# A change to a kernel

A Trainium2 kernel in Tile. Each change is traced through the code before it is run; then its result is given, and at the end why.

## The inputs

From the reference program:

~~~python
D_MODEL = 1024
BATCH = 1
SEQ = 512
DEPTH = 2
CTX_LEN = 256
GRID_W = 64
FOURIER_WIDTH = D_MODEL // 4
N_FOURIER_HEADS = 4
FOURIER_HEAD_DIM = FOURIER_WIDTH // N_FOURIER_HEADS
V_HEAD_DIM = 64
QK_NOPE_DIM = 64
QK_ROPE_DIM = 32
QK_HEAD_DIM = QK_NOPE_DIM + QK_ROPE_DIM
N_MLA_HEADS = (D_MODEL - FOURIER_WIDTH) // V_HEAD_DIM
MLA_WIDTH = N_MLA_HEADS * V_HEAD_DIM
Q_LORA_RANK = 384
KV_LORA_RANK = 128
MIX_WIDTH = FOURIER_WIDTH + MLA_WIDTH
IN_PROJ_WIDTH = FOURIER_WIDTH + Q_LORA_RANK + KV_LORA_RANK + QK_ROPE_DIM
D_FF = 2816
CONV_WIDTH = 3
ROPE_THETA = 10000.0
NORM_EPS = 1e-6
Q_BLOCK = 128
SOFTMAX_SCALE = QK_HEAD_DIM ** -0.5
N_MOD = 6
kernel_name = "hybrid_fourier_mla_convffn_dit"
_drawn_inputs = setup_inputs
def setup_inputs(seed: int = 0) -> dict:
    key = jax.random.key(seed)
    ks = jax.random.split(key, 24)
    f32 = jnp.float32
    def nrm(k, shape, scale):
        return jax.random.normal(k, shape, f32) * scale
    def gain(k, shape):
        return 1.0 + 0.02 * jax.random.normal(k, shape, f32)
    L, D = DEPTH, D_MODEL
    return {
        "x": jax.random.normal(ks[0], (BATCH, SEQ, D), f32),
        "c": jax.random.normal(ks[1], (BATCH, D), f32),
        "ctx": jax.random.normal(ks[2], (BATCH, CTX_LEN, D), f32),
        "c_ctx": jax.random.normal(ks[3], (D,), f32),
        "w_ada": nrm(ks[4], (L, D, N_MOD * D), 0.5 * D ** -0.5),
        "b_ada": nrm(ks[5], (L, N_MOD * D), 0.02),
        "g_mix": gain(ks[6], (L, D)),
        "w_in": nrm(ks[7], (L, D, IN_PROJ_WIDTH), D ** -0.5),
        "w_fourier": nrm(ks[8], (L, FOURIER_WIDTH, FOURIER_WIDTH), FOURIER_WIDTH ** -0.5),
        "b_fourier": nrm(ks[9], (L, FOURIER_WIDTH), 0.02),
        "g_q_a": gain(ks[10], (L, Q_LORA_RANK)),
        "w_q_b": nrm(ks[11], (L, Q_LORA_RANK, N_MLA_HEADS * QK_HEAD_DIM), Q_LORA_RANK ** -0.5),
        "g_kv_a": gain(ks[12], (L, KV_LORA_RANK)),
        "w_kv_b": nrm(ks[13], (L, KV_LORA_RANK, N_MLA_HEADS * (QK_NOPE_DIM + V_HEAD_DIM)), KV_LORA_RANK ** -0.5),
        "w_out": nrm(ks[14], (L, MIX_WIDTH, D), MIX_WIDTH ** -0.5),
        "g_ffn": gain(ks[15], (L, D)),
        "w_up": nrm(ks[16], (L, D, 2 * D_FF), D ** -0.5),
        "w_dw": nrm(ks[17], (L, CONV_WIDTH, 2 * D_FF), CONV_WIDTH ** -0.5),
        "b_dw": nrm(ks[18], (L, 2 * D_FF), 0.02),
        "w_down": nrm(ks[19], (L, D_FF, D), D_FF ** -0.5),
        "g_final": gain(ks[20], (D,)),
    }
def setup_inputs(seed=0):
    import zlib
    import numpy as np
    out = dict(_drawn_inputs(seed))
    spreads = {}
    factors = {'ctx': 4.223,
     'g_mix': 8.0,
     'b_fourier': 8.0,
     'g_q_a': 8.0,
     'g_kv_a': 8.0,
     'g_ffn': 6.201,
     'b_dw': 6.966,
     'g_final': 2.95}
    for name, (base, spread) in spreads.items():
        noise = np.random.default_rng([zlib.crc32(name.encode()), seed]).standard_normal(out[name].shape)
        drawn = base * np.exp(spread * noise) if base else spread * noise
        out[name] = __import__('jax').numpy.asarray(drawn.astype(out[name].dtype))
    for name, factor in factors.items():
        out[name] = (out[name] * factor).astype(out[name].dtype)
    return out
~~~

## The kernel

This version passes the check below. Parts that the changes do not touch are left out, as marked.

~~~python
from contextlib import ExitStack
import numpy as np
import concourse.bass as bass
from concourse import mybir
from concourse.masks import make_identity
F32 = mybir.dt.float32
F32R = mybir.dt.float32r
AF = mybir.ActivationFunctionType
ALU = mybir.AluOpType
AX = mybir.AxisListType
DRAM = bass.MemoryType.DRAM
PSUM = bass.MemoryType.PSUM
P = 128
D = 1024
KD = D // P
NL, NC, NT = 512, 256, 768
DEPTH = 2
GRID_W = 64
FW = 256
HD = 64
ROPE = 32
QK = 96
NH = 12
NPAIR = NH // 2
QR = 384
D_FF = 2816
NFF = D_FF // P
EPS = 1e-6
SM_SCALE = float(QK ** -0.5)
THETA = 10000.0
LAT = (0, NL)
CTX = (NL, NT)
FULL = (0, NT)
V_BADA, V_GMIX, V_GFFN, V_GQ, V_GKV, V_BF = 0, 48, 56, 64, 67, 68
NVEC = 70
V_DW, V_BDW, NDW = 0, 132, 176
NF = 258
NFC = 130
def f(ap):
    return ap.bitcast(F32)
def bc(ap, n):
    return ap.unsqueeze(len(ap.shape)).to_broadcast(list(ap.shape) + [n])
class Emit:
    def __init__(self, ctx, tc, A):
        self.tc, self.nc, self.A = tc, tc.nc, A
        nc = self.nc
        e = ctx.enter_context
        self.cp = e(tc.tile_pool(name="cp", bufs=1))
        self.sb = e(tc.tile_pool(name="sb", bufs=1))
        self.ps = e(tc.tile_pool(name="ps", bufs=1, space=PSUM))
        self.dr = e(tc.tile_pool(name="dr", bufs=1, space=DRAM))
        self.uid = 0
    NB = 2
    def nm(self, s):
        self.uid += 1
        return f"{s}_{self.uid}"
    SLOTS = {"H": 16, "x": 8, "q": 8, "k": 8, "v": 6, "p": 9, "qs": 2, "wr": 3, "wh": 4, "wl": 4}
    def t(self, tag, dt=F32, shape=None):
        return self.sb.tile(shape or [P, NT], dt, name=self.nm(tag), tag=tag, bufs=self.SLOTS[tag])
    def big(self):
        return self.ps.tile([P, 1024], F32, name=self.nm("big"), tag="big", bufs=2)
    def sm(self):
        return self.ps.tile([P, 512], F32, name=self.nm("sm"), tag="sm", bufs=4)
    def weight(self, src, nk, m=P, heng="act", leng="dve", tags=("wh", "wl")):
        nc = self.nc
        raw = self.t("wr", F32, [P, nk, m])
        nc.sync.dma_start(out=raw, in_=src)
        step = max(1, 512 // m)
        parts = []
        for i, k0 in enumerate(range(0, nk, step)):
            k1 = min(nk, k0 + step)
            wh = self.t(tags[0], F32R, [P, k1 - k0, m])
            wl = self.t(tags[1], F32R, [P, k1 - k0, m])
            pick = lambda e: e if isinstance(e, str) else e[i % len(e)]
            self.split(wh, wl, raw[:, k0:k1, :], pick(heng), pick(leng))
            parts.append((wh, wl))
        return [(parts[k // step][0][:, k % step, :], parts[k // step][1][:, k % step, :]) for k in range(nk)]
    def split(self, h, l, x, heng="act", leng="dve"):
        nc = self.nc
        if heng == "act":
            nc.scalar.copy(out=h, in_=x)
        elif heng == "dve":
            nc.vector.tensor_copy(out=h, in_=x)
        else:
            nc.gpsimd.tensor_scalar(out=h, in0=x, scalar1=1.0, scalar2=1.0, op0=ALU.mult, op1=ALU.mult)
        eng = nc.vector if leng == "dve" else nc.gpsimd
        eng.tensor_tensor(out=l, in0=x, in1=f(h), op=ALU.subtract)
    def mm3(self, out, w, x, start, stop):
        mm = self.nc.tensor.matmul
        (wh, wl), (xh, xl) = w, x
        mm(out, wh, xh, start=start, stop=False)
        mm(out, wh, xl, start=False, stop=False)
        mm(out, wl, xh, start=False, stop=stop)
    def consts(self):
        nc, A = self.nc, self.A
        cp = self.cp
        self.cc = cp.tile([P, KD, 2], F32, name="cc")
        nc.sync.dma_start(out=self.cc, in_=A["c2"])
        self.sc = cp.tile([P, KD, 32], F32, name="sc")
        nc.vector.memset(self.sc, 0.0)
        nc.scalar.activation(out=self.sc[:, :, 0:2], in_=self.cc, func=AF.Silu)
        self.vec = []
        self.mod = []
        self.A1 = []
        self.A2 = []
        self.gq = []
        for l in range(DEPTH):
            self.vec.append(cp.tile([P, NVEC], F32, name=f"vec{l}"))
            self.mod.append(cp.tile([P, 48, 2], F32, name=f"mod{l}"))
            self.A1.append(cp.tile([P, KD, 2], F32, name=f"a1_{l}"))
            self.A2.append(cp.tile([P, KD, 2], F32, name=f"a2_{l}"))
            self.gq.append(cp.tile([P, 3], F32, name=f"gq{l}"))
        nc.sync.dma_start(out=self.vec[0], in_=A["vec"][0])
        self.ident = cp.tile([P, P], F32, name="ident")
        make_identity(nc, self.ident)
        self.ones = cp.tile([P, P], F32, name="ones")
        nc.vector.memset(self.ones, 1.0)
    def late_consts(self):
        nc, A, cp = self.nc, self.A, self.cp
        self.rope = cp.tile([P, 2, NL], F32, name="rope")
        self.tc.keep_in_program_order(nc.sync.dma_start(out=self.rope, in_=A["rope"]))
        nc.sync.dma_start(out=self.vec[1], in_=A["vec"][1])
        self.gfin = cp.tile([P, KD], F32, name="gfin")
        nc.sync.dma_start(out=self.gfin, in_=A["g_final"])
        for l in range(DEPTH):
            nc.vector.tensor_scalar(out=self.gq[l], in0=self.vec[l][:, V_GQ:V_GQ + 3], scalar1=SM_SCALE, scalar2=None, op0=ALU.mult)
    def ada(self, l, ch, tags):
        nc = self.nc
        ws = []
        for k in range(KD):
            w = self.t(tags[k % (len(tags) - 1)], F32, [P, 512])
            nc.sync.dma_start(out=w, in_=self.A["w_ada"][l, ch, k])
            ws.append(w)
        def run():
            acc = self.sm()
            for k in range(KD):
                g = k % 4
                nc.tensor.matmul(acc[32 * g:32 * g + 32, :], self.sc[:, k, :], ws[k], start=k < 4, stop=k >= 4)
            r = self.t(tags[-1], F32, [P, 512])
            nc.scalar.copy(out=r, in_=acc)
            return lambda: fin(r)
        def fin(r):
            tp = self.sm()
            for q in range(4):
                nc.tensor.transpose(out=tp[:, q * P:(q + 1) * P], in_=r[:, q * P:(q + 1) * P], identity=self.ident)
            c0 = 4 * ch
            m = self.mod[l][:, c0:c0 + 4, :]
            view = tp.rearrange("p (q j s) -> p q s j", q=4, j=4)[:, :, 0:2, :]
            nc.vector.tensor_reduce(out=m, in_=view, axis=AX.X, op=ALU.add)
# ... lines 150 to 157 left out
        return run
    def ada_rows(self):
        nc, A = self.nc, self.A
        cut = NT
        tiles = [(0, c) for c in range(40, 48)] + [(1, c) for c in range(48)]
        groups = [tiles[i:i + 3] for i in range(0, len(tiles), 3)]
        hold = {}
        def start():
            c0, c1, rest = (self.t("p") for _ in range(3))
            for s, c in enumerate((c0, c1)):
                nc.sync.dma_start(out=c, in_=A["c_row"][s:s + 1, :cut].to_broadcast([P, cut]))
                nc.sync.dma_start(out=rest[:, 256 * s:256 * s + 256], in_=A["c_row"][s:s + 1, cut:].to_broadcast([P, D - cut]))
            for c in (c0, c1, rest[:, :512]):
                nc.scalar.activation(out=c[:, :], in_=c[:, :], func=AF.Silu)
            hold["c"] = [(c0, rest[:, 0:256]), (c1, rest[:, 256:512])]
        def load(gi):
            n = len(groups[gi])
            ws = [self.t("p") for _ in range(n)]
            tail = self.t("p", F32, [P, 3, D - cut])
            nc.sync.dma_start(out=tail[:, :n, :], in_=A["w_ada_t"][gi, :, :n, cut:])
            for j in range(n):
                nc.sync.dma_start(out=ws[j], in_=A["w_ada_t"][gi, :, j, :cut])
            hold["w"] = [(ws[j], tail[:, j, :]) for j in range(n)]
        def dots(gi):
            n = len(groups[gi])
            part = self.sb.tile([P, 2, 3, 2], F32, name=self.nm("part"), tag="part", bufs=2)
            ws = hold.pop("w")
            junk = self.t("p")
            for j in range(n):
                l, c = groups[gi][j]
                for s in range(1 if l == 1 and c >= 16 else 2):
                    for q in range(2):
                        w = ws[j][q]
                        dot = nc.vector.scalar_tensor_tensor(out=junk[:, :w.shape[-1]], in0=w, scalar=1.0, in1=hold["c"][s][q], op0=ALU.mult, op1=ALU.mult, accum_out=part[:, q, j, s:s + 1])
                        self.tc.keep_in_program_order(dot)
            i = 0
            while i < n:
                l, c = groups[gi][i]
                both = not (l == 1 and c >= 16)
                m = len([g for g in groups[gi][i:] if g[0] == l and (not (l == 1 and g[1] >= 16)) == both])
                e = 2 if both else 1
                mod = self.mod[l][:, c:c + m, :e]
                nc.vector.tensor_tensor(out=mod, in0=part[:, 0, i:i + m, :e], in1=part[:, 1, i:i + m, :e], op=ALU.add)
                nc.vector.tensor_tensor(out=mod, in0=mod, in1=bc(self.vec[l][:, V_BADA + c:V_BADA + c + m], e), op=ALU.add)
                i += m
        def job(i):
            if i == 0:
                start()
            if i > 0:
                dots(i - 1)
            if i < len(groups):
                load(i)
            else:
                for a, c, v, e in ((self.A1[1], 8, V_GMIX, 2), (self.A2[1], 32, V_GFFN, 1)):
                    nc.vector.scalar_tensor_tensor(out=a[:, :, :e], in0=self.mod[1][:, c:c + KD, :e], scalar=1.0, in1=bc(self.vec[1][:, v:v + KD], e), op0=ALU.add, op1=ALU.mult)
        return [lambda i=i: job(i) for i in range(len(groups) + 1)]
    def stat_begin(self, cnt):
        return {"acc": None, "n": 0, "cnt": cnt}
    def sq_add(self, st, xk):
        nc = self.nc
        sq = self.t("p")[:, :xk.shape[-1]]
        nc.scalar.activation(out=sq, in_=xk, func=AF.Square)
        eps = EPS * st["cnt"] / P
        if st["n"] == 0:
            st["acc"] = sq
        elif st["n"] == 1:
            nc.vector.scalar_tensor_tensor(out=sq, in0=st["acc"], scalar=eps, in1=sq, op0=ALU.add, op1=ALU.add)
            st["acc"] = sq
        else:
            nc.vector.tensor_tensor(out=st["acc"], in0=st["acc"], in1=sq, op=ALU.add)
        st["n"] += 1
    def stat_end(self, st):
        nc = self.nc
        acc, cnt = st["acc"], st["cnt"]
        n = acc.shape[-1]
        if st["n"] == 1:
            nc.vector.tensor_scalar(out=acc, in0=acc, scalar1=EPS * cnt / P, scalar2=None, op0=ALU.add)
        s = self.sm()[:, :n]
        nc.tensor.matmul(s, self.ones, acc, start=True, stop=True)
        y = self.t("p")[:, :n]
        u = self.t("p")[:, :n]
        nc.scalar.activation(out=y, in_=s, func=AF.Ln, scale=1.0 / cnt)
        nc.scalar.activation(out=y, in_=y, func=AF.Exp, scale=-0.5)
        nc.scalar.activation(out=u, in_=y, func=AF.Square)
        nc.vector.scalar_tensor_tensor(out=u, in0=s, scalar=-0.5 / cnt, in1=u, op0=ALU.mult, op1=ALU.mult)
        nc.vector.scalar_tensor_tensor(out=y, in0=u, scalar=1.5, in1=y, op0=ALU.add, op1=ALU.mult)
        return y
    def norm_apply(self, x, rstd, seg, a, b, s, H, keep=False):
        nc = self.nc
        lo, hi = seg
        n = hi - lo
        for k in range(KD):
            v = self.t("qs")[:, :n]
            nc.vector.scalar_tensor_tensor(out=v, in0=x[k][:, lo:hi], scalar=a[:, k, s:s + 1], in1=rstd, op0=ALU.mult, op1=ALU.mult)
            h, l = H[k]
            nc.scalar.activation(out=h[:, lo:hi], in_=v, func=AF.Identity, bias=b[:, k, s:s + 1])
            nc.vector.scalar_tensor_tensor(out=l[:, lo:hi], in0=v, scalar=b[:, k, s:s + 1], in1=f(h)[:, lo:hi], op0=ALU.add, op1=ALU.subtract)
            if keep:
                nc.gpsimd.tensor_scalar(out=x[k][:, lo:hi], in0=v, scalar1=1.0, scalar2=b[:, k, s:s + 1], op0=ALU.mult, op1=ALU.add)
    def affine(self, x, k0, k1, s, seg, H):
        nc = self.nc
        lo, hi = seg
        for k in range(k0, k1):
            h, l = H[k]
            c = 4 * (k // 2) + 2 + k % 2
            a, b = self.A1[0][:, k, s:s + 1], self.mod[0][:, c, s:s + 1]
            xk = x[k][:, lo:hi]
            nc.scalar.activation(out=h[:, lo:hi], in_=xk, func=AF.Identity, scale=a, bias=b)
            eng = nc.vector if k % 2 == 0 else nc.gpsimd
            eng.tensor_scalar(out=xk, in0=xk, scalar1=a, scalar2=b, op0=ALU.mult, op1=ALU.add)
            nc.vector.tensor_tensor(out=l[:, lo:hi], in0=xk, in1=f(h)[:, lo:hi], op=ALU.subtract)
    def norm_x(self, x, seg):
        lo, hi = seg
        st = self.stat_begin(D)
        for k in range(KD):
            self.sq_add(st, x[k][:, lo:hi])
        return self.stat_end(st)
    def hl(self, tag):
        return self.t(tag, F32R), self.t(tag, F32R)
    def xs(self, p, lo, hi):
        return p[0][:, lo:hi], p[1][:, lo:hi]
    def group(self, names, l):
        accs = {}
        for n in names:
            segs = [LAT] if l == 1 and n[0] in "qf" else [LAT, CTX]
            if n not in ("q1", "f0") or len(names) == 2:
                b = self.big()
                accs[n] = [(b[:, lo:hi], lo, hi) for lo, hi in segs], [(b[:, :segs[-1][1]], 0, segs[-1][1])]
            else:
                pc = [(self.sm()[:, :hi - lo], lo, hi) for lo, hi in segs]
                accs[n] = pc, pc
        return accs
    def feed(self, accs, ws, H, ks, segs=(LAT, CTX)):
        for k in ks:
            for n in accs:
                for acc, lo, hi in accs[n][0]:
                    if (lo, hi) in segs:
                        self.mm3(acc, ws[n][k], self.xs(H[k], lo, hi), k == 0, k == KD - 1)
    def w_in(self, l, H, pre, fillers, begun):
        nc, A = self.nc, self.A
# ... lines 298 to 345 left out
        for lo, hi in segs:
# ... lines 347 to 356 left out
    def rot(self, raw):
        nc = self.nc
        sh = self.t("p")
        nc.vector.stream_shuffle(out=sh[:, :NL], in_=raw[:, :NL], mask=[(i + 16) % 32 for i in range(32)])
        nc.vector.tensor_tensor(out=sh[:, :NL], in0=sh[:, :NL], in1=self.rope[:, 1, :], op=ALU.mult)
        nc.gpsimd.tensor_tensor(out=raw[:, :NL], in0=raw[:, :NL], in1=self.rope[:, 0, :], op=ALU.mult)
        nc.vector.tensor_tensor(out=raw[:, :NL], in0=raw[:, :NL], in1=sh[:, :NL], op=ALU.add)
    def dft_c(self):
        raw, h, l = self.t("qs", F32, [P, 256]), self.t("v", F32R, [P, 256]), self.t("v", F32R, [P, 256])
        self.nc.sync.dma_start(out=raw, in_=self.A["dft_c"])
        self.split(h, l, raw)
        return h, l
    def dft_tabs(self, s, th, tl):
        src = self.A["dft_x"] if s else self.A["dft_l"]
        n, half = src.shape[0], src.shape[-1]
        tabs = []
        for i in range(n):
            raw = self.t("qs", F32, [P, 2, half])
            self.nc.sync.dma_start(out=raw, in_=src[i])
            h, l = self.t(th, F32R, [P, 2, half]), self.t(tl, F32R, [P, 2, half])
            self.split(h, l, raw)
            tabs.append((h, l))
        return tabs
    def fourier(self, l, o, segs, mix):
# ... lines 381 to 384 left out
        for lo, hi in segs:
# ... lines 386 to 389 left out
            AB = []
# ... lines 391 to 423 left out
    def attention(self, l, o, segs, mix, fillers):
# ... lines 425 to 427 left out
        K = {}
# ... lines 429 to 434 left out
        Q = {}
        def fresh(c):
            K[c], Q[c] = self.hl("k"), self.hl("q")
            r = slice(64, 128) if c % 2 == 0 else slice(0, 64)
            for dst, src in zip(K[c], krs):
                nc.gpsimd.tensor_scalar(out=dst[r, :], in0=f(src)[r, :], scalar1=1.0, scalar2=1.0, op0=ALU.mult, op1=ALU.mult)
            if c:
                r = slice(rope_at[c] ^ 32, (rope_at[c] ^ 32) + 32)
                o = rope_at[c]
                zero = self.ident[r, o:o + 32].unsqueeze(1).to_broadcast([32, nq // 32, 32])
                for dst in Q[c]:
                    nc.gpsimd.tensor_scalar(out=dst[r, :nq].rearrange("p (a b) -> p a b", b=32), in0=zero, scalar1=1.0, scalar2=1.0, op0=ALU.mult, op1=ALU.mult)
        def heads(w, xin, dst, cuts):
            for lo, hi in cuts:
                acc = self.sm()[:, :hi - lo]
                for k in range(len(xin)):
                    self.mm3(acc, w[k], self.xs(xin[k], lo, hi), k == 0, k == len(xin) - 1)
                for j in range(2):
                    h, lw = dst[j]
                    r = slice(64 * j, 64 * j + 64)
                    nc.scalar.copy(out=h[r, lo:hi], in_=acc[r])
                    nc.vector.tensor_tensor(out=lw[r, lo:hi], in0=acc[r], in1=f(h)[r, lo:hi], op=ALU.subtract)
# ... lines 457 to 476 left out
        def scores(p, qt):
# ... lines 478 to 480 left out
            for j in range(2):
                c = 2 * (p % 2) + j
                r = rows[c]
                (kh, kl), (qh, ql) = K[c], Q[c]
                if nk == NT:
                    b = self.big()
                    ranges = ((0, 512), (512, 768))
                else:
                    b = self.sm()
                    ranges = ((0, 256),)
                for lo, hi in ranges:
                    self.mm3(b[:, lo:hi], (qh[r, q0:q0 + P], ql[r, q0:q0 + P]), (kh[r, k0 + lo:k0 + hi], kl[r, k0 + lo:k0 + hi]), True, True)
                st = self.sb.tile([P, 4], F32, name=self.nm("st"), tag="st", bufs=6)
                nc.vector.tensor_reduce(out=st[:, 0:1], in_=b[:, :nk], axis=AX.X, op=ALU.max, negate=True)
                e = self.t("p")
                nc.scalar.activation(out=e[:, :nk], in_=b[:, :nk], func=AF.Exp, bias=st[:, 0:1], accum_out=st[:, 1:2])
                nc.vector.reciprocal(out=st[:, 2:3], in_=st[:, 1:2])
                nc.gpsimd.tensor_scalar(out=e[:, :nk], in0=e[:, :nk], scalar1=st[:, 2:3], scalar2=1.0, op0=ALU.mult, op1=ALU.mult)
                Pn.append(e)
            return p, qt, Pn, k0 // P, nk // P
        PT = {}
        def av(u):
# ... lines 503 to 507 left out
            for j in range(2):
                for g, i0 in enumerate(range(0, nt, 3)):
                    n = min(nt, i0 + 3) - i0
                    tp = self.sm()[:, :n * P].rearrange("p (i q) -> p i q", q=P)
                    for i in range(n):
                        nc.tensor.transpose(out=tp[:, i, :], in_=Pn[j][:, (i0 + i) * P:(i0 + i + 1) * P], identity=self.ident)
                    eng = nc.scalar.copy if g == 0 else nc.vector.tensor_copy
                    eng(out=PT[j][g][:, :n, c:c + P], in_=tp)
            if c == 0:
                return
            acc = self.sm()[:, :2 * P]
            for i in range(nt):
                for j in range(2):
                    hd = (2 * p + j) * HD
                    nc.tensor.matmul(acc[64 * j:64 * j + 64], V[t0 + i][:, hd:hd + HD], PT[j][i // 3][:, i % 3, :], start=i == 0, stop=i == nt - 1)
            h, lw = mix[2 + p]
            q = slice((qt - 1) * P, (qt + 1) * P)
            nc.scalar.copy(out=h[:, q], in_=acc)
            nc.vector.tensor_tensor(out=lw[:, q], in0=acc, in1=f(h)[:, q], op=ALU.subtract)
        project(0)
        ahead = [scores(0, qt) for qt in range(1)]
        self.fourier(l, o, segs, mix)
        wv = [self.weight(A["w_v"][l, i], 1, 384)[0] for i in range(2)]
        V = []
        for tt in range(NT // P):
            v = self.t("v")
            for i in range(2):
                acc = self.sm()[:, :384]
                self.mm3(acc, self.xs(ckv, tt * P, tt * P + P), wv[i], True, True)
                (nc.scalar.copy if i == 0 else nc.vector.tensor_copy)(out=v[:, i * 384:i * 384 + 384], in_=acc)
            V.append(v)
        pend = []
        nqt = nq // P
        for p in range(NPAIR):
            mix[2 + p] = self.hl("H")
            for qt in range(nqt):
                u = ahead.pop(0) if ahead else scores(p, qt)
                if qt == 1 and p + 1 < NPAIR:
                    project(p + 1)
                if len(pend) >= 2:
                    av(pend.pop(0))
                pend.append(u)
                if fillers:
                    fillers.pop(0)()
        while pend:
            av(pend.pop(0))
    def load_x(self, segs, srcs):
        x = [self.t("x") for _ in range(KD)]
        for k in range(KD):
            for (lo, hi), src in zip(segs, srcs):
                self.nc.sync.dma_start(out=x[k][:, lo:hi], in_=src[:, k, :])
        return x
    def ln_exp(self):
        self.tc.keep_in_program_order(self.nc.scalar.preload_act_table_set("natural_log_exp_and_others"))
    def strm(self, lo):
        return 0 if lo < NL else 1
    def project_x(self, load, nk, src, gate, x, segs, done, tick=lambda m: None, stagger=False):
        nc = self.nc
        st = [self.stat_begin(D) for _ in segs] if done else None
        nb = self.NB
        order = [(m, (0, 1)) for m in range(nb)]
        order += [(m, (0,)) for m in range(nb, 8)] + [(m, (1,)) for m in range(7, nb - 1, -1)]
        if not done:
            order = [(m, tuple(range(len(segs)))) for m in range(KD)]
        ws = {}
        late = []
        def flush():
            while late:
                s, xm = late.pop(0)
                self.sq_add(st[s], xm)
                if st[s]["n"] == KD:
                    done(s, self.stat_end(st[s]))
        if stagger:
            order = order[2:]
            accs = {}
            for m in range(2):
                ws[m] = load(m, ("wh", "wl"))
                for s, (lo, hi) in enumerate(segs):
                    acc = accs[m, s] = self.sm()[:, :hi - lo]
                    for k in range(nk - 1):
                        self.mm3(acc, ws[m][k], self.xs(src(k), lo, hi), k == 0, False)
            for m in range(2):
                for s, (lo, hi) in enumerate(segs):
                    self.mm3(accs[m, s], ws[m][nk - 1], self.xs(src(nk - 1), lo, hi), False, True)
                    xm = x[m][:, lo:hi]
                    c = self.strm(lo)
                    nc.vector.scalar_tensor_tensor(out=xm, in0=accs[m, s], scalar=gate[:, m, c:c + 1], in1=xm, op0=ALU.mult, op1=ALU.add)
                tick(m)
        for m, ss in order:
            if m not in ws:
                ws = {**{a: b for a, b in ws.items() if a == m - 1}, m: load(m, ("v", "v") if done and m < 6 and ss == (1,) and m % 2 else ("wh", "wl"))}
            wide = self.big() if m == 0 and done else None
            for s in ss:
                lo, hi = segs[s]
                acc = wide[:, lo:hi] if wide is not None else self.sm()[:, :hi - lo]
                for k in range(nk):
                    self.mm3(acc, ws[m][k], self.xs(src(k), lo, hi), k == 0, k == nk - 1)
                xm = x[m][:, lo:hi]
                c = self.strm(lo)
                nc.vector.scalar_tensor_tensor(out=xm, in0=acc, scalar=gate[:, m, c:c + 1], in1=xm, op0=ALU.mult, op1=ALU.add)
                if done:
                    flush()
                    late.append((s, xm))
            tick(m)
        flush()
    def w_out(self, l, mix, x, segs, done):
        load = lambda m, tags: self.weight(self.A["w_out"][l, m], KD, leng=("dve", "pool"), tags=tags)
        self.project_x(load, KD, lambda k: mix[k], self.mod[l][:, 16:24, :], x, segs, done)
    def pre_up(self, l):
        return {i: [self.weight(self.A["w_up"][l, i, gv], KD, heng="pool", leng="pool", tags=("q", "k")) for gv in range(2)] for i in range(1 if l == 0 else 2)}
    def ffn_first(self, l, x, H, fillers, pre, done, xs_dr):
        nc, A = self.nc, self.A
        vec = self.sb.tile([P, NDW], F32, name=self.nm("dw"), tag="dw", bufs=1)
        nc.sync.dma_start(out=vec, in_=A["dw"][l])
        gt = self.mod[l][:, 40:48, :]
        segs = (LAT, CTX)
        HF = NT // 2
        G, dram = {}, {}
        resident = range(16, NFF)
        def dw(gv, i, t):
            ft = gv * NFF + i
            return vec[:, V_DW + t * 44 + ft:V_DW + t * 44 + ft + 1]
        def bdw(gv, i):
            ft = gv * NFF + i
            return vec[:, V_BDW + ft:V_BDW + ft + 1]
        def gated(i, ys):
            nc.vector.tensor_tensor(out=ys[1], in0=ys[0], in1=ys[1], op=ALU.mult)
            if i in resident:
                G[i] = (self.t("q", F32R), self.t("k", F32R))
                self.split(*G[i], ys[1])
            else:
                dram[i] = self.dr.tile([P, NT], F32, name=self.nm("g"))
                nc.sync.dma_start(out=dram[i], in_=ys[1])
        def up(i):
            ws = pre.get(i) or [self.weight(A["w_up"][l, i, gv], KD) for gv in range(2)]
            bs = []
            for gv in range(2):
                if i % 2 == 0:
                    b = self.big()
                    bs.append([b[:, lo:hi] for lo, hi in segs])
                else:
                    bs.append([self.sm()[:, :hi - lo] for lo, hi in segs])
            for s, sg in enumerate(segs):
                for k in range(KD):
                    for gv in range(2):
                        self.mm3(bs[gv][s], ws[gv][k], self.xs(H[k], *sg), k == 0, k == KD - 1)
            ys = []
            for gv in range(2):
# ... lines 656 to 665 left out
        H = [H[k] for k in range(KD)]
        half = lambda t, c: [(h[:, c * HF:c * HF + HF], lw[:, c * HF:c * HF + HF]) for h, lw in t]
        B = {"11": half(H[:4], 0), "21": half(H[4:], 0), "22": half(H[4:], 1), "T1": half(H[:4], 1), "T2": [], "T3": [], "T4": []}
        first = []
        def combos():
            for j in range(4):
# ... lines 672 to 678 left out
                nc.vector.tensor_tensor(out=t4, in0=t2, in1=b21, op=ALU.add)
                first.append(t1)
                for n, src, tag, leng in (("T2", t2, "x", "dve"), ("T3", t3, "x", "pool"), ("T4", t4, "qk"[j % 2], "dve")):
                    o = self.t(tag, F32R, [P, 2, HF])
                    self.split(o[:, 0, :], o[:, 1, :], src, leng=leng)
                    B[n].append((o[:, 0, :], o[:, 1, :]))
        def combos_last():
            for (h, lw), src in zip(B["T1"], first):
                self.split(h, lw, src)
        def sums(i):
            gate, val = (self.t("wr", F32, [P, 2, 4 * P]) for _ in range(2))
            for gv, raw in enumerate((gate, val)):
                nc.sync.dma_start(out=raw, in_=A["w_up"][l, i, gv].rearrange("p (a k) m -> p a (k m)", a=2))
            a11, a12, a21, a22 = gate[:, 0, :], gate[:, 1, :], val[:, 0, :], val[:, 1, :]
            add = lambda o, a, b: nc.gpsimd.tensor_tensor(out=o, in0=a, in1=b, op=ALU.add)
            s1, s2 = (self.t("qs", F32, [P, 4 * P]) for _ in range(2))
            W = {}
            def sp(n, src, leng):
                wh, wl = self.t("wh", F32R, [P, 4 * P]), self.t("wl", F32R, [P, 4 * P])
                self.split(wh, wl, src, leng=leng)
                W[n] = [(wh[:, j * P:j * P + P], wl[:, j * P:j * P + P]) for j in range(4)]
            add(s1, a21, a22)
            sp("11", a11, "dve")
            add(s2, s1, a11)
            sp("s2", s2, "pool")
            sp("12", a12, "dve")
            add(a21, a21, a11)
            sp("s3", a21, "pool")
            add(a12, a12, s2)
            sp("s1", s1, "pool")
            sp("22", a22, "pool")
            sp("s4", a12, "pool")
            return W
        def up7(i):
            W = sums(i)
            us = [self.t("v") for _ in range(2)]
            u11, u12, u21, u22 = (us[g][:, c * HF:c * HF + HF] for g in range(2) for c in range(2))
            v, wide = nc.vector, []
            def prod(a, b):
                if a in ("s1", "22"):
                    if not wide:
                        t = self.big()
                        wide.extend((t[:, 512:512 + HF], t[:, :HF]))
                    acc = wide.pop()
                else:
                    acc = self.sm()[:, :HF]
                for j in range(4):
                    self.mm3(acc, W[a][j], B[b][j], j == 0, j == 3)
                return acc
            nc.scalar.copy(out=u11, in_=prod("11", "11"))
            v.tensor_tensor(out=u12, in0=prod("s2", "T2"), in1=u11, op=ALU.add)
            v.tensor_tensor(out=u11, in0=prod("12", "21"), in1=u11, op=ALU.add)
            v.tensor_tensor(out=u21, in0=prod("s3", "T3"), in1=u12, op=ALU.add)
            p5 = prod("s1", "T1")
            v.scalar_tensor_tensor(out=u22, in0=p5, scalar=-1.0, in1=u21, op0=ALU.mult, op1=ALU.subtract)
            v.tensor_tensor(out=u12, in0=p5, in1=u12, op=ALU.add)
            v.tensor_tensor(out=u21, in0=prod("22", "T4"), in1=u21, op=ALU.subtract)
            v.tensor_tensor(out=u12, in0=prod("s4", "22"), in1=u12, op=ALU.add)
            ys = []
            for gv in range(2):
                u, y = us[gv], self.t("v")
                nc.scalar.activation(out=y[:, 1:NT], in_=u[:, 0:NT - 1], func=AF.Identity, bias=bdw(gv, i), scale=dw(gv, i, 0))
                nc.scalar.copy(out=y[:, 0:NL + 1:NL], in_=bdw(gv, i).to_broadcast([P, 2]))
                v.scalar_tensor_tensor(out=y, in0=u, scalar=dw(gv, i, 1), in1=y, op0=ALU.mult, op1=ALU.add)
                v.memset(u[:, NL:NL + 1], 0.0)
                v.scalar_tensor_tensor(out=y[:, 0:NT - 1], in0=u[:, 1:NT], scalar=dw(gv, i, 2), in1=y[:, 0:NT - 1], op0=ALU.mult, op1=ALU.add)
                if gv == 0:
                    nc.scalar.activation(out=y, in_=y, func=AF.Silu)
                ys.append(y)
            gated(i, ys)
        def down(g0, g1, last, stagger=False):
            load = lambda m, tags: self.weight(A["w_down"][l, m, :, g0:g1, :], g1 - g0, leng=("dve", "pool") if last else "pool", tags=tags)
            self.project_x(load, g1 - g0, lambda k: G[g0 + k], gt, x, segs, done if last else None, lambda m: tick(m % 8 < 7 and not last), stagger)
        def tick(due):
            if due and fillers:
                fillers.pop(0)()
        up(0)
        combos()
        up(1)
        combos_last()
        for i in range(2, NFF):
            up7(i)
            tick(i in (4, 6, 8, 10, 12, 14, 16, 18, 20))
        x[:] = [self.t("x") for _ in range(KD)]
        for k in range(KD):
            nc.sync.dma_start(out=x[k], in_=xs_dr[:, k, :])
        def fetch(ids, th, tl):
            for i in ids:
                raw = self.t("v")
                nc.sync.dma_start(out=raw, in_=dram[i])
                G[i] = (self.t(th, F32R), self.t(tl, F32R))
                self.split(*G[i], raw, leng="pool")
        fetch(range(0, 8), "H", "H")
        down(16, NFF, False, True)
        fetch(range(8, 16), "q", "k")
        down(0, 8, False)
        while fillers:
            fillers.pop(0)()
        self.ln_exp()
        down(8, 16, True)
    def ffn(self, l, x, H, segs, fillers, pre, done):
        nc = self.nc
        vec = self.sb.tile([P, NDW], F32, name=self.nm("dw"), tag="dw", bufs=1)
        nc.sync.dma_start(out=vec, in_=self.A["dw"][l])
        gt = self.mod[l][:, 40:48, :]
        streams = [LAT, CTX] if segs[-1][1] == NT else [LAT]
        nt = segs[-1][1]
        G = {}
        groups = [(0, 7), (7, 14), (14, 22)]
        def up(i, pre):
            ys, bs = [], []
            ws = pre or [self.weight(self.A["w_up"][l, i, gv], KD) for gv in range(2)]
            for gv in range(2):
                if i % 2 == 0:
                    b = self.big()
                    bs.append({s: b[:, s[0]:s[1]] for s in streams})
                else:
                    bs.append({s: self.sm()[:, :s[1] - s[0]] for s in streams})
            loops = [(gv, k) for k in range(KD) for gv in range(2)] if i == 0 else [(gv, k) for gv in range(2) for k in range(KD)]
            def mms(gv, k, sg):
                s = streams[self.strm(sg[0])]
                self.mm3(bs[gv][s][:, sg[0] - s[0]:sg[1] - s[0]], ws[gv][k], self.xs(H[k], *sg), k == 0, k == KD - 1)
            if pre:
                for sg in segs:
# ... lines 803 to 809 left out
            for gv in range(2):
                ft = gv * NFF + i
                y = self.t("v")
                dw = lambda t: vec[:, V_DW + t * 44 + ft:V_DW + t * 44 + ft + 1]
                for s in streams:
                    s0, s1 = s
# ... lines 816 to 828 left out
        def down(g0, g1, last):
            load = lambda m, tags: self.weight(self.A["w_down"][l, m, :, g0:g1, :], g1 - g0, leng=("dve", "pool") if last else "dve", tags=tags)
            self.project_x(load, g1 - g0, lambda k: G[g0 + k], gt, x, segs if last or len(streams) == 2 else [LAT], done if last else None, lambda m: tick(m in (2, 5)))
        def tick(due):
            if due and fillers:
                fillers.pop(0)()
        nxt = 0
        for gi, (g0, g1) in enumerate(groups):
            lastg = gi == len(groups) - 1
            while nxt < min(NFF, g1 + (0 if lastg else 1)):
                up(nxt, pre.get(nxt))
                nxt += 1
                tick(nxt % 4)
            if lastg:
                while fillers:
                    fillers.pop(0)()
                self.ln_exp()
                down(g0, g1, True)
                return
            down(g0, g1, False)
    def program(self):
        nc, A = self.nc, self.A
        self.consts()
        x = [self.t("x") for _ in range(KD)]
        idx = {"kv": 0, "q0": 1, "q1": 2, "q2": 3}
        def begin(s, seg, src):
            lo, hi = seg
            for k in range(KD):
                nc.sync.dma_start(out=x[k][:, lo:hi], in_=src[:, k, :])
            rstd = self.norm_x(x, seg)
            for k in range(KD):
                eng = nc.gpsimd if k % 4 == 3 else nc.vector
                eng.tensor_tensor(out=x[k][:, lo:hi], in0=x[k][:, lo:hi], in1=rstd, op=ALU.mult)
        self.ln_exp()
        begin(0, LAT, A["xT"])
        H = [self.hl("H") for _ in range(KD)]
        first = ("kv", "q0")
        runs = [self.ada(0, 0, "qkv")]
        pre = {n: self.weight(A["w_in"][0, idx[n]], KD, leng="pool") for n in first}
        runs.append(self.ada(0, 1, "qkv"))
        begun = self.group(first, 0)
        for i in range(2):
            ks = range(2 * i, 2 * i + 2)
# ... lines 872 to 888 left out
        self.late_consts()
        spill = None
        for l in range(DEPTH):
            first = l == 0
            segs = [LAT, CTX] if first else [LAT]
            fl = self.ada_jobs(0, range(4, 8), "qkq") if first else []
            o = self.w_in(l, H, pre, fl, begun if first else {})
            while fl:
                fl.pop(0)()
            mix = {m: self.hl("H") for m in range(2)}
            fl = self.ada_jobs(0, range(8, 10), "HH") if first else []
            self.attention(l, o, segs, mix, fl)
            x = self.load_x(segs, [A["xT"], A["ctxT"]] if first else [spill])
            fsegs = segs if first else [(0, 256), (256, 512)]
            pre = self.pre_up(l)
            xs_dr = self.dr.tile([P, KD, NT], F32, name="xs_dr") if first else None
            def normed(s, rstd):
                if first:
                    lo, hi = fsegs[s]
                    for k in range(KD):
                        nc.sync.dma_start(out=xs_dr[:, k, lo:hi], in_=x[k][:, lo:hi])
                self.norm_apply(x, rstd, fsegs[s], self.A2[l], self.mod[l][:, 24:32, :], s if first else 0, mix, first)
            self.w_out(l, mix, x, fsegs, normed)
            nxt = {}
            def next_layer(s, rstd):
                if s == 0:
                    nxt["H"] = [self.hl("H") for _ in range(KD)]
                self.norm_apply(x, rstd, fsegs[s], self.A1[1], self.mod[1][:, 0:8, :], s, nxt["H"])
                if s == 0:
                    nxt["spill"] = self.dr.tile([P, KD, NL], F32, name="spill")
                    for k in range(KD):
                        nc.sync.dma_start(out=nxt["spill"][:, k, :], in_=x[k][:, :NL])
            def final(s, rstd):
                lo, hi = fsegs[s]
                for k in range(0, KD, 2):
                    y = self.t("p")[:, :2 * (hi - lo)].rearrange("p (j n) -> p j n", j=2)
                    for j in range(2):
                        nc.vector.scalar_tensor_tensor(out=y[:, j, :], in0=x[k + j][:, lo:hi], scalar=self.gfin[:, k + j:k + j + 1], in1=rstd, op0=ALU.mult, op1=ALU.mult)
                    nc.sync.dma_start(out=A["out"][:, k:k + 2, lo:hi], in_=y)
            fl = self.ada_rows() if first else []
            if first:
                self.ffn_first(l, x, mix, fl, pre, next_layer, xs_dr)
            else:
                self.ffn(l, x, mix, fsegs, fl, pre, final)
            if first:
                H, pre, spill = nxt["H"], {}, nxt["spill"]
    def ada_jobs(self, l, chunks, tags):
        hold = {}
        def job(c):
            fin = hold.pop("fin", None)
            if fin:
                fin()
            run = hold.pop("run", None)
            if run:
                hold["fin"] = run()
            if c is not None:
                hold["run"] = self.ada(l, c, tags)
        return [lambda c=c: job(c) for c in list(chunks) + [None, None]]
def dft_tables(n):
    half = n // 2 + 2
    i = np.arange(n)[:, None] * np.arange(half)[None, :]
    ang = 2.0 * np.pi * (i % n) / n
    sc = 1.0 / np.sqrt(n)
    t = np.stack([np.cos(ang) * sc, np.sin(ang) * sc], axis=1)
    t[:, :, n // 2 + 1:] = 0.0
    return t.astype(np.float32).reshape(n // P, P, 2, half)
def shape_constants():
    k = np.arange(HD)
    ang = 2.0 * np.pi * ((k[:, None] * k[None, :]) % HD) / HD
    c = np.zeros((P, 256), np.float64)
    for g in range(2):
# ... lines 960 to 966 left out
    q = np.tile(np.arange(GRID_W, dtype=np.float32), rows)
    a = np.concatenate([r[:, None] * inv, q[:, None] * inv], axis=-1).astype(np.float32)
    cos, sin = np.cos(a.astype(np.float64)).T, np.sin(a.astype(np.float64)).T
    rope = np.stack([np.concatenate([cos, cos]), np.concatenate([-sin, sin])], axis=1)
    rope = np.tile(rope, (4, 1, 1)).astype(np.float32)
# ... lines 972 to 977 left out
def mtiles(w, k):
    n = w.shape[-1] // P
    return w.reshape(DEPTH, k, P, n, P).transpose(0, 3, 2, 1, 4)
def feat(v):
    return v.reshape(-1, P).T
def layout(i):
# ... lines 984 to 993 left out
    a["w_ada_t"] = cols.reshape(D, -1, 3, P).transpose(1, 3, 2, 0)
    a["c_row"] = np.concatenate([i["c"], i["c_ctx"][None]], axis=0)
    order = [perm + list(range(2 * KD, 48)), list(range(48))]
    a["vec"] = np.stack([np.concatenate([
        feat(i["b_ada"][l])[:, order[l]], feat(i["g_mix"][l]), feat(i["g_ffn"][l]), feat(i["g_q_a"][l]),
        feat(i["g_kv_a"][l]), feat(i["b_fourier"][l])], axis=1) for l in range(DEPTH)])
    a["dw"] = np.stack([np.concatenate([feat(i["w_dw"][l]), feat(i["b_dw"][l])], axis=1) for l in range(DEPTH)])
# ... lines 1001 to 1003 left out
    q = i["w_q_b"].reshape(DEPTH, QR, NH, QK)
    order = [4 * g + h for g in range(NH // 4) for h in (3, 1, 0, 2)]
    q = np.concatenate([q[..., :64].reshape(DEPTH, QR, 768), q[:, :, order, 64:].reshape(DEPTH, QR, 384)], axis=-1)
    a["w_q"] = mtiles(q, 3)
    kv = i["w_kv_b"].reshape(DEPTH, P, NH, 128)
    a["w_k"] = kv[..., :64].reshape(DEPTH, P, NPAIR, P).transpose(0, 2, 1, 3)
    a["w_v"] = kv[..., 64:].reshape(DEPTH, P, 2, 384).transpose(0, 2, 1, 3)
    a["w_four"] = mtiles(i["w_fourier"], 2)
    a["w_out"] = mtiles(i["w_out"], KD)
    a["w_up"] = mtiles(i["w_up"], KD).reshape(DEPTH, 2, NFF, P, KD, P).transpose(0, 2, 1, 3, 4, 5)
    a["w_down"] = mtiles(i["w_down"], NFF)
    a["g_final"] = feat(i["g_final"])
    return {k: np.ascontiguousarray(v) for k, v in a.items()}
def kernel(**inputs):
# ... lines 1018 to 1020 left out
    arrays = layout(inputs)
    nc = bacc.Bacc("TRN2", target_bir_lowering=False, num_devices=1)
    A = {}
    for name, v in arrays.items():
        A[name] = nc.dram_tensor(f"in_{name}", v.shape, mybir.dt.from_np(v.dtype), kind="ExternalInput").ap()
    A["out"] = nc.dram_tensor("out_0", (P, KD, NL), F32, kind="ExternalOutput").ap()
# ... lines 1027 to 1032 left out
~~~

## The check

Each version is built for the chip and then run in the instruction-level simulator with its race detector on. The run must end, and the outputs must be finite and agree with the reference within bounds. A version can fail by a data race, a semaphore race, a deadlock, NaN or inf, wrong values, a read of memory that it has not written, or a refusal by the build. The simulator fills memory that was never written with NaN and refuses most reads of bytes that still belong to an earlier tile. Tile gives a tile its slot at its first write; tiles of one tag take their slots in the order in which the code first writes them, while other ready work may be reordered; a deadlock over slots is found when the kernel is built.

## Change 1, to the kernel above

~~~diff
--- before.py
+++ after.py
@@ -170,10 +170,12 @@
             for c in (c0, c1, rest[:, :512]):
                 nc.scalar.activation(out=c[:, :], in_=c[:, :], func=AF.Silu)
             hold["c"] = [(c0, rest[:, 0:256]), (c1, rest[:, 256:512])]
+        early = 5
         def load(gi):
             n = len(groups[gi])
-            ws = [self.t("p") for _ in range(n)]
-            tail = self.t("p", F32, [P, 3, D - cut])
+            tags = "kqkq" if gi < early else "pppp"
+            ws = [self.t(tags[j]) for j in range(n)]
+            tail = self.t(tags[3], F32, [P, 3, D - cut])
             nc.sync.dma_start(out=tail[:, :n, :], in_=A["w_ada_t"][gi, :, :n, cut:])
             for j in range(n):
                 nc.sync.dma_start(out=ws[j], in_=A["w_ada_t"][gi, :, j, :cut])
@@ -182,7 +184,7 @@
             n = len(groups[gi])
             part = self.sb.tile([P, 2, 3, 2], F32, name=self.nm("part"), tag="part", bufs=2)
             ws = hold.pop("w")
-            junk = self.t("p")
+            junk = self.t("q" if gi < early else "p")
             for j in range(n):
                 l, c = groups[gi][j]
                 for s in range(1 if l == 1 and c >= 16 else 2):
@@ -203,6 +205,7 @@
         def job(i):
             if i == 0:
                 start()
+                self.ln_exp()
             if i > 0:
                 dots(i - 1)
             if i < len(groups):
@@ -578,17 +581,19 @@
                 if st[s]["n"] == KD:
                     done(s, self.stat_end(st[s]))
         if stagger:
-            order = order[2:]
+            order = order[3:]
             accs = {}
-            for m in range(2):
+            for m in range(3):
                 ws[m] = load(m, ("wh", "wl"))
+                wide = self.big() if m == 0 else None
                 for s, (lo, hi) in enumerate(segs):
-                    acc = accs[m, s] = self.sm()[:, :hi - lo]
-                    for k in range(nk - 1):
+                    acc = accs[m, s] = self.sm()[:, :hi - lo] if m else wide[:, lo:hi]
+                    for k in range(4):
                         self.mm3(acc, ws[m][k], self.xs(src(k), lo, hi), k == 0, False)
-            for m in range(2):
+            for m in range(3):
                 for s, (lo, hi) in enumerate(segs):
-                    self.mm3(accs[m, s], ws[m][nk - 1], self.xs(src(nk - 1), lo, hi), False, True)
+                    for k in range(4, nk):
+                        self.mm3(accs[m, s], ws[m][k], self.xs(src(k), lo, hi), False, k == nk - 1)
                     xm = x[m][:, lo:hi]
                     c = self.strm(lo)
                     nc.vector.scalar_tensor_tensor(out=xm, in0=accs[m, s], scalar=gate[:, m, c:c + 1], in1=xm, op0=ALU.mult, op1=ALU.add)
@@ -610,9 +615,9 @@
                     late.append((s, xm))
             tick(m)
         flush()
-    def w_out(self, l, mix, x, segs, done):
+    def w_out(self, l, mix, x, segs, done, tick):
         load = lambda m, tags: self.weight(self.A["w_out"][l, m], KD, leng=("dve", "pool"), tags=tags)
-        self.project_x(load, KD, lambda k: mix[k], self.mod[l][:, 16:24, :], x, segs, done)
+        self.project_x(load, KD, lambda k: mix[k], self.mod[l][:, 16:24, :], x, segs, done, tick)
     def pre_up(self, l):
         return {i: [self.weight(self.A["w_up"][l, i, gv], KD, heng="pool", leng="pool", tags=("q", "k")) for gv in range(2)] for i in range(1 if l == 0 else 2)}
     def ffn_first(self, l, x, H, fillers, pre, done, xs_dr):
@@ -700,8 +705,8 @@
             add(s1, a21, a22)
             sp("11", a11, "dve")
             add(s2, s1, a11)
+            sp("12", a12, "dve")
             sp("s2", s2, "pool")
-            sp("12", a12, "dve")
             add(a21, a21, a11)
             sp("s3", a21, "pool")
             add(a12, a12, s2)
@@ -726,8 +731,9 @@
                     self.mm3(acc, W[a][j], B[b][j], j == 0, j == 3)
                 return acc
             nc.scalar.copy(out=u11, in_=prod("11", "11"))
+            p2 = prod("12", "21")
             v.tensor_tensor(out=u12, in0=prod("s2", "T2"), in1=u11, op=ALU.add)
-            v.tensor_tensor(out=u11, in0=prod("12", "21"), in1=u11, op=ALU.add)
+            v.tensor_tensor(out=u11, in0=p2, in1=u11, op=ALU.add)
             v.tensor_tensor(out=u21, in0=prod("s3", "T3"), in1=u12, op=ALU.add)
             p5 = prod("s1", "T1")
             v.scalar_tensor_tensor(out=u22, in0=p5, scalar=-1.0, in1=u21, op0=ALU.mult, op1=ALU.subtract)
@@ -758,7 +764,7 @@
         combos_last()
         for i in range(2, NFF):
             up7(i)
-            tick(i in (4, 6, 8, 10, 12, 14, 16, 18, 20))
+            tick(i in (5, 8, 11, 14, 17, 20))
         x[:] = [self.t("x") for _ in range(KD)]
         for k in range(KD):
             nc.sync.dma_start(out=x[k], in_=xs_dr[:, k, :])
@@ -908,7 +914,9 @@
                     for k in range(KD):
                         nc.sync.dma_start(out=xs_dr[:, k, lo:hi], in_=x[k][:, lo:hi])
                 self.norm_apply(x, rstd, fsegs[s], self.A2[l], self.mod[l][:, 24:32, :], s if first else 0, mix, first)
-            self.w_out(l, mix, x, fsegs, normed)
+            fl = self.ada_rows() if first else []
+            ticks = iter(range(99))
+            self.w_out(l, mix, x, fsegs, normed, lambda m: fl.pop(0)() if first and next(ticks) < 6 else None)
             nxt = {}
             def next_layer(s, rstd):
                 if s == 0:
@@ -925,7 +933,6 @@
                     for j in range(2):
                         nc.vector.scalar_tensor_tensor(out=y[:, j, :], in0=x[k + j][:, lo:hi], scalar=self.gfin[:, k + j:k + j + 1], in1=rstd, op0=ALU.mult, op1=ALU.mult)
                     nc.sync.dma_start(out=A["out"][:, k:k + 2, lo:hi], in_=y)
-            fl = self.ada_rows() if first else []
             if first:
                 self.ffn_first(l, x, mix, fl, pre, next_layer, xs_dr)
             else:
~~~

### Trace

**Step 1. The hunks, in order.**
- `ada_rows.load`: groups `gi < 5` take weight tiles from tags `k,q,k` and the tail from `q`. Later groups still use up to four `p` tiles.
- `dots`: `junk` is a `q` tile for `gi < 5`, else `p`.
- `job`: job 0 also calls `self.ln_exp()`.
- `project_x` stagger branch: three output tiles instead of two. Output 0 is in a `big` tile, outputs 1 and 2 are in `sm`. The split is at k = 4, and tags `wh`, `wl` are touched.
- `w_out`: takes a `tick` and passes it to `project_x`.
- `sums`: the split of `12` moves before that of `s2` (tags `wh`, `wl`).
- `up7`: the product `12` is computed before `s2` and held as `p2` (tag `sm`).
- `ffn_first`: ticks at i = 5, 8, 11, 14, 17, 20.
- `program`: `ada_rows()` is built before `w_out` of layer 0, and the first six ticks there run its jobs. The later `fl` line is removed.

**Step 2. q and k slots in jobs 0 to 4.** Each tag has 8 slots. `pre_up(0)` covers i = 0 and two gv. Each `weight` with nk = 8 and m = 128 has step 4, so two parts. That holds 4 `q` and 4 `k` tiles until `up(0)`. Attention's Q and K tiles have had their last readers by then.
Job 0 adds 2 `k` and 2 `q`, so both tags stand at 6. Job 1 runs `dots(0)`, whose junk makes 7 `q`, then `load(1)` writes its tail (8 `q`) and two `k` (8 `k`). Its one further `q` tile needs a release. `dots(0)` is the last reader of group 0's tiles and needs nothing later, so the slot comes. Jobs 2 to 4 repeat this. Does this leg stall? No: every wait is on a `dots` written earlier.

**Step 3. Shapes and sources.** `self.t(tags[j])` is [P, 768] F32. The tail is [P, 3, 256], also 768 elements, and `q`/`k` are already used with `self.hl` at [P, NT], so slot size does not grow. The `dots` of these groups write `mod[0]` columns 40 to 47 and columns of `mod[1]`. `w_out` reads `mod[0][:, 16:24]` and `normed` reads columns 24 to 31, so the earlier writes touch nothing in use there.

**Step 4. Which jobs run inside w_out.** With `done` set and `nb = 2`, the order is (0,(0,1)), (1,(0,1)), (2,(0,)) to (7,(0,)), then (7,(1,)) down to (2,(1,)). `tick(m)` ends each entry. `next(ticks) < 6` holds for six calls, after m = 0, 1, 2, 3, 4, 5. These run jobs 0 to 5. Job 5 is `dots(4)` then `load(5)`, and 5 is not below `early`, so `load(5)` takes `"pppp"`. Its consumer `dots(5)` is in job 6, which first comes at the tick of i = 5 in the `up7` loop, after all of `w_out`.

**Step 5. p slots around m = 5.** The pool has `"p": 9`. Do `sq_add` tiles still fit?
- `start()` took three `p` tiles (c0, c1, rest). `hold["c"]` is read by later `dots`. There are 56 column tiles, so 19 groups. Stream 1 is read while c < 16 in layer 1, up to tile 23 in group 7, and stream 0 to the end. All three are live at group 5.
- Statistics of stream 0: m = 0 gives a tile. m = 1 folds it into a new one, which remains `st["acc"]`. One is live.
- Statistics of stream 1: (1, x0) and (1, x1) are flushed by m = 2, s = 0. One accumulator is live and awaits entries at the end of the order.
- At m = 5 the flush does `sq_add(st[0], x4)`; its temporary is released by the add into the accumulator. Then `late` holds (0, x5), and tick 5 runs `load(5)`.
- `groups[5]` has n = 3, so three weight tiles and a tail: four `p`.

Total live: 3 + 1 + 1 + 4 = 9, exactly all slots.

**Step 6. The next p tile.** At m = 6, s = 0, `flush()` runs `sq_add(st[0], x5)`: `sq = self.t("p")`, written by `nc.scalar.activation(out=sq, ...)`. This is a tenth live tile. What could release one first?
- c0, c1, rest: readers in `dots(5)` and beyond.
- The four tiles of `load(5)`: read only in `dots(5)`. Its `junk` is itself a `p` tile, since 5 is not below `early`, first written after this `sq` in code order. It cannot overtake it within the tag.
- Accumulator 0: last read in `stat_end`, which needs this very `sq`.
- Accumulator 1: last read in its own `stat_end`, after further `sq` tiles.

Could `sq` take its slot before `load(5)`'s tiles? Tiles of one tag are first written in code order, and `load(5)`'s DMAs come earlier, so no. Every holder waits on something behind the blocked write. This is a cycle over slots.

**Step 7. Was the count already tight?** In the version before, `ada_rows` ran only inside `ffn_first`: 3 + 4 + 1 junk = 8 of 9. `while fillers: fillers.pop(0)()` drained it before `down(8, 16, True)` made statistics tiles. The two populations never met; now they do.

**Step 8. Stagger branch.** nk = 6 gives two parts per output tile (k 0–3 and k 4–5). Outputs 0, 1, 2 want six `wh` of 4 slots. The first loop reads exactly part one, so those parts of outputs 0 and 1 are released before output 2's two parts are written: live are 0b, 1b, 2a, 2b, which is four. PSUM needs one `big` and four `sm`, within 2 and 4. Starts and stops remain k = 0 and k = nk − 1. This branch fits.

**Step 9. up7 and sums.** The splits now come in order 11, 12, s2, s3, s1, 22, s4, and the products follow the same order, so the four `wh` slots rotate. `a12` is split before `add(a12, a12, s2)`. `p2` reads no `u11`; `u12` still takes `u11` before the overwrite. The arithmetic is unchanged.

**Step 10. Remaining jobs and names.** Of 20 jobs, 14 are left for ffn ticks and the drain loop. The lambda's `fl` is bound before `w_out` and not rebound before use. For layer 1, `first` is false, so `fl.pop` is not reached.

**Step 11. Weighing.** The only fault is in steps 5 and 6, and it depends on no timing: nine `p` tiles pinned while a tenth is needed to free any. The forecast is a slot deadlock, found when the kernel is built.

Verdict before the run: it deadlocks (chance of passing: 5 in 100).

### Result

The version deadlocked.

~~~text
DeadlockException: Deadlock detected!
Tile dw_2723_13071 (needed by I-13072, InstDMACopy from kernel.py::788) is waiting for a slot of tag 'dw' of pool 'sb' (bufs=1); all of that tag's slots are held by dw_1027_4609.
Tile p_964_4236 (needed by I-4237, InstActivation from kernel.py::222) is waiting for a slot of tag 'p' of pool 'sb' (bufs=9); all of that tag's slots are held by p_884_3836, p_885_3837, p_886_3838, p_899_3919, p_912_3982, p_954_4192, p_955_4193, p_956_4194, p_957_4195.
Tile v_1004_4477 (needed by I-4479, InstTensorCopy from kernel.py::81) is waiting for a slot of tag 'v' of pool 'sb' (bufs=6); all of that tag's slots are held by v_1002_4473, v_1003_4474, v_988_4395, v_989_4396, v_990_4399, v_991_4400.
Tile wh_1009_4512 (needed by I-4514, InstTensorCopy from kernel.py::81) is waiting for a slot of tag 'wh' of pool 'sb' (bufs=4); all of that tag's slots are held by wh_959_4202, wh_961_4206, wh_995_4434, wh_997_4438.
Tile wr_1058_4797 (needed by I-4798, InstDMACopy from kernel.py::67) is waiting for a slot of tag 'wr' of pool 'sb' (bufs=3); all of that tag's slots are held by wr_1001_4471, wr_1008_4510, wr_1053_4787.
If the tiles on a line above must be live at the same time, raise bufs= for their tag or give some of them another tag.
  line 1034, in kernel: with tile.TileContext(nc, schedule_with_timeline_sim=True) as tc, ExitStack() as ctx:
~~~

## Trying a fix

Steps 4 to 6 of the trace found this fault. The waiting `p_964_4236` is their tenth tile, written by the `Square` at line 222. The nine holders include `p_954_4192` to `p_957_4195`, matching `load(5)`'s four tiles. Because `early = 5` stops one group short of the six ticks, job 5 takes `p`.

~~~diff
--- before.py
+++ after.py
@@ -171,5 +171,5 @@
                 nc.scalar.activation(out=c[:, :], in_=c[:, :], func=AF.Silu)
             hold["c"] = [(c0, rest[:, 0:256]), (c1, rest[:, 256:512])]
-        early = 5
+        early = 6
         def load(gi):
             n = len(groups[gi])
~~~

Group 5 now sits in `q` and `k`, so during `w_out` tag `p` holds three column tiles, two accumulators and a temporary: 6 of 9. `up(0)` releases the four prefetched tiles per tag, leaving room for two T4 tiles beside group 5's two; its junk makes 5 `q`. Group 6 first needs `p` after `combos_last`. The risk is the left-out part of `combos`, which now meets three held `p` tiles, or another fault hidden so far. Chance of passing: 85 in 100.

The patched version passed the check.

The run confirms that slots for group 5 outside `p` cure the deadlock at build time; the patched version was not run on a chip. No order is added and no part of the change is given up. Ending `w_out`'s jobs at `next(ticks) < 5` would be another place. "6 of 9" leaves out `stat_end`: its `y` and `u` come after accumulator 0's last read, and with accumulator 1 and the next temporary they can make it 7. The left-out part of `combos` was guessed at.

## Why change 1 failed

The rule, from the check's statement and the message, is that a tile takes its slot at its first write, in code order within its tag, and waits while all slots of that tag are held. Job 5's tiles have their readers in job 6, written after all of `w_out`. Before the change `ada_rows` ran only inside `ffn_first` and was drained before `down(8, 16, True)` began its statistics.

On a chip. The build stops while the instructions are being ordered, so no program exists and nothing reaches a chip.

The trace in hindsight. Steps 4 to 6 decided it and hold: six jobs run in `w_out`, and nine `p` tiles are live when the flush at m = 6 wants a tenth.

Recounted: 56 column tiles make 19 groups and 20 jobs, and 14 jobs remain after `w_out`; `q` and `k` stand at 6 after job 0; step 7's 3 + 4 + 1 is 8.

The patched version keeps the `q`/`k` loads and widens them by one group. It also keeps the six jobs in `w_out`, the `ln_exp` call of job 0, the three-output stagger and the reordered `12` product. What steps 2, 8 and 9 found to fit is thus settled as far as the check goes, though no hunk was tested alone. Step 2's remark that attention's Q and K tiles had their last readers leans partly on left-out lines of `attention`. No second fault showed.

To carry over. When work that holds tiles is moved to a place where other tiles of the same tag are live, count that tag's live tiles at each first write there, including those whose last reader lies further on. A full tag only makes the next tile wait; it is a deadlock when no holder can be released without that tile. Where the tag depends on an index, as with `early`, compare that index with the number of jobs that run there.
